# A change to a kernel

A Trainium2 kernel in raw Bass. Each change is traced through the code before it is run; then its result is given, and at the end why.

## The inputs

From the reference program:

~~~python
D_MODEL = 1024
BATCH = 1
SEQ = 256
DEPTH = 2
GRID_W = 64
CTX_LEN = 256
HEAD_DIM = 64
A_HEADS = (D_MODEL // HEAD_DIM) // 2
A_KV_HEADS = 2
A_WIDTH = A_HEADS * HEAD_DIM
B_HEADS = (D_MODEL // HEAD_DIM) // 2
B_WIDTH = B_HEADS * HEAD_DIM
DECAY_LORA = 64
ICLR_LORA = 64
GATE_LORA = 128
C_HEADS = D_MODEL // HEAD_DIM
C_KV_HEADS = 4
C_WIDTH = C_HEADS * HEAD_DIM
WINDOW = 128
Q_BLOCK = 128
D_FF = 2816
N_MOD = 9
ROPE_THETA = 10000.0
EPS = 1e-6
GN_EPS = 64e-5
NEG_BIG = -1e30
A_COLS = A_WIDTH + 2 * A_KV_HEADS * HEAD_DIM
A_SPLITS = (A_WIDTH, A_WIDTH + A_KV_HEADS * HEAD_DIM)
RWKV_COLS = 3 * B_WIDTH + 2 * DECAY_LORA + 2 * ICLR_LORA + GATE_LORA
RWKV_SPLITS = (B_WIDTH, 2 * B_WIDTH, 3 * B_WIDTH, 3 * B_WIDTH + 2 * DECAY_LORA,
               3 * B_WIDTH + 2 * DECAY_LORA + 2 * ICLR_LORA)
EVEN_COLS = A_COLS + RWKV_COLS
ODD_COLS = C_WIDTH + 2 * C_KV_HEADS * HEAD_DIM
ODD_SPLITS = (C_WIDTH, C_WIDTH + C_KV_HEADS * HEAD_DIM)
FN_GROUPS = 4
DA_HEADS = 4
def setup_inputs(seed=0):
    out = dict(first_inputs(seed))
    for name, value in second_inputs(seed + 1).items():
        if name != "x":
            out[name + "_2"] = value
    return out
def setup_inputs(seed=0):
    import zlib
    import numpy as np
    out = dict(_drawn_inputs(seed))
    spreads = {}
    factors = {'q_gain': 8.0,
     'k_gain': 8.0,
     'rwkv_w2': 4.224,
     'rwkv_k_k': 6.839,
     'rwkv_k_a': 4.961,
     'rwkv_gn_w': 8.0,
     'rwkv_gn_b': 8.0,
     'sink': 8.0,
     'g_mix_2': 8.0,
     'g_ffn_2': 6.708,
     'b_gate_2': 8.0,
     'lam_2': 4.88,
     'subln_g_2': 8.0,
     'rpb_2': 8.0,
     'conv_b_2': 7.06,
     'g_final_2': 2.846}
    for name, (base, spread) in spreads.items():
        noise = np.random.default_rng([zlib.crc32(name.encode()), seed]).standard_normal(out[name].shape)
        drawn = base * np.exp(spread * noise) if base else spread * noise
        out[name] = __import__('jax').numpy.asarray(drawn.astype(out[name].dtype))
    for name, factor in factors.items():
        out[name] = (out[name] * factor).astype(out[name].dtype)
    return out
~~~

## The kernel

This version passes the check below. Parts that the changes do not touch are left out, as marked.

~~~python
from contextlib import ExitStack
import math
import numpy as np
import concourse.bass as bass
from concourse import mybir
F32 = mybir.dt.float32
F32R = mybir.dt.float32r
ALU = mybir.AluOpType
ACT = mybir.ActivationFunctionType
AXX = mybir.AxisListType.X
P = 128
D = 1024
KD = 8
FF = 2816
KF = 22
NT = 512
EPS = 1e-6
GN_EPS = 64e-5
LAT = (0, 256)
CTX = (256, 512)
EB = math.exp(-0.5)
class Queue:
    def __init__(self, sem):
        self.sem = sem
        self.n = 0
        self.ops = []
        self.past = {}
    def wait(self, toks):
        for t in toks:
            if t is None:
                continue
            if isinstance(t, list):
                self.wait(t)
                continue
            s, v = t
            if self.past.get(id(s), 0) < v:
                self.past[id(s)] = v
                self.ops.append(lambda e, s=s, v=v: e.wait_ge(s, v))
    def put(self, fn, after=(), signal=True):
        self.wait(after)
        if signal:
            self.n += 1
            self.ops.append(lambda e: fn(e).then_inc(self.sem, 1))
            return (self.sem, self.n)
        self.ops.append(fn)
        return None
    def link(self, fn, after=()):
        return self.put(fn, [(self.sem, self.n)] + list(after))
    def now(self):
        return (self.sem, self.n)
    def replay(self, e):
        for f in self.ops:
            f(e)
CST = {}
# ... lines 55 to 62 left out
NCST = _at
NW = 28160
PAIR = 12288
XTRA = 26112
VEC = {}
# ... lines 68 to 74 left out
    VEC[_n] = (_at, _w)
    _at += _w
NVEC = _at
def constants():
    c = np.zeros((P, NCST), np.float32)
    def put(name, a):
        o, w = CST[name]
        a = np.asarray(a, np.float32)
        assert a.shape[1] == w, name
        c[:a.shape[0], o:o + w] = a
# ... lines 85 to 103 left out
    a1 = np.tile(np.repeat(ang, 2, axis=1), (1, 2)).T
# ... lines 105 to 107 left out
    a2 = np.tile(a2, (1, 2)).T
# ... lines 109 to 127 left out
    two = lambda a: np.tile(a, (2, 1))
# ... lines 129 to 137 left out
def program(nc, A, out, dbg=None):
    ctx = ExitStack()
    with ctx:
        def sb(name, shape):
            return ctx.enter_context(nc.sbuf_tensor(name, shape, F32))
        def sem(name):
            return ctx.enter_context(nc.semaphore(name))
        banks = [ctx.enter_context(nc.psum_tensor(f"bank{i}", [P, 512], F32)) for i in range(8)]
        PE, AC, DV, GP, SP = (Queue(sem("s_" + n)) for n in ("pe", "act", "dve", "pool", "sp"))
        X = sb("X", [P, KD, NT])
        with nc.sbuf_tensor("HF", [P, KD, NT], F32) as HF:
            pass
        HH = ctx.enter_context(nc.sbuf_tensor("HH", [P, KD, NT], F32R))
        with nc.sbuf_tensor("H", [P, KD, NT], F32) as H:
            pass
        HL = ctx.enter_context(nc.sbuf_tensor("HL", [P, KD, NT], F32R))
        NS = 3
        ring = [sb(f"ring{i}", [P, 4, 512]) for i in range(NS)]
        with nc.sbuf_tensor("W", [P, NW], F32) as W:
            pass
        WR = ctx.enter_context(nc.sbuf_tensor("WR", [P, NW], F32R))
        cst = sb("cst", [P, NCST])
        vec = sb("vec", [P, NVEC])
        MODS = [sb("MOD0", [P, 72, 2]), sb("MOD1", [P, 72, 2])]
        silc = sb("silc", [P, KD, 2])
# ... lines 163 to 168 left out
        s_skew = sem("s_skew")
# ... lines 170 to 172 left out
        def C(name, a=0, b=None, p0=0, p1=P):
            o, w = CST[name]
            return cst[p0:p1, o + a:o + (w if b is None else b)]
        def Vc(name, j=0, p0=0, p1=P):
            return vec[p0:p1, VEC[name][0] + j:VEC[name][0] + j + 1]
# ... lines 178 to 186 left out
        def pair(i):
            o = PAIR + 4096 * (plan[i][6] % 2)
            return [WR[:, o + 2048 * j:o + 2048 * j + 2048].rearrange("p (k c) -> p k c", k=4) for j in range(2)]
# ... lines 190 to 204 left out
        def split_ahead(upto):
            load_ahead()
            while st_["split"] < len(plan) and plan[st_["split"]][3] <= st_["epoch"]:
# ... lines 208 to 220 left out
                load_ahead()
        def slab(parts, kc, w, kind="split"):
            i = st_["i"]
            st_["i"] += 1
            if st_["planning"]:
                n = sum(p[5] == "split" for p in plan)
                plan.append((parts, kc, w, st_["epoch"], st_["raw_epoch"], kind, n))
                return i, None
            load_ahead()
            if kind == "raw":
                return i, raw_ready[i]
            split_ahead(plan[i][6])
# ... lines 233 to 235 left out
        def done_slab(i, tok):
            if plan[i][5] == "raw":
                freed[i] = tok
            else:
                pair_last[plan[i][6] % 2] = tok
        def release(raw=None):
            st_["epoch"] += 1
            if raw is not None:
                st_["raw_epoch"] += 1
                for i in range(NS):
                    freed[raw - i] = [PE.now(), DV.now(), AC.now()]
        bank_n = [0]
        bank_free = [None] * 8
        busy = set()
        def take():
            while True:
                b = bank_n[0] % 8
                bank_n[0] += 1
                if b not in busy:
                    return b
        def mm(o, l, r, start, stop, after=(), signal=False):
            return PE.put(lambda e: e.matmul(o, l, r, start=start, stop=stop, skip_group_check=True),
                          after, signal)
        def mm3(o, l, r, start, stop, after=(), signal=False):
            mm(o, l[0], r[0], start, False, after)
            mm(o, l[0], r[1], False, False)
            return mm(o, l[1], r[0], False, stop, (), signal)
        def lin(wt, groups, K, rhs, ntok, rhs_ready, consume, bg=None):
            for gi, cols in enumerate(groups):
                bs = [take() for _ in cols]
                busy.update(bs)
                k0 = 0
                while k0 < K:
                    kc = min(4, K - k0)
                    runs = []
                    for m, c in enumerate(cols):
                        if runs and runs[-1][0] + runs[-1][1] == c:
                            runs[-1][1] += P
                        else:
                            runs.append([c, P, m * P])
                    si, ready = slab([(wt[k0 * P:(k0 + kc) * P, c:c + w], 0, o) for c, w, o in runs],
                                     kc, P * len(cols))
                    hi, lo = pair(si)
                    PE.wait([ready])
                    tok = None
                    for m, b in enumerate(bs):
                        if k0 == 0:
                            PE.wait([bank_free[b]])
                        for k in range(kc):
                            last = k0 + k == K - 1
                            sig = last or (m == len(bs) - 1 and k == kc - 1)
                            rh, rl = rhs(k0 + k)
                            t = mm3(banks[b][:, 0:ntok], (hi[:, k, m * P:(m + 1) * P], lo[:, k, m * P:(m + 1) * P]),
                                    (rh[:, 0:ntok], rl[:, 0:ntok]), k0 + k == 0, last,
                                    [rhs_ready[k0 + k]] if rhs_ready else (), sig)
                            if last:
                                bank_free[b] = consume(gi, m, banks[b], t)
                                busy.discard(b)
                            if sig:
                                tok = t
                    done_slab(si, tok)
                    k0 += kc
                    if bg:
                        next(bg, None)
                        next(bg, None)
        def lin_tm(wt, c0, width, K, lhs, tiles, lhs_ready, consume):
            bs = [take() for _ in tiles]
            for k0 in range(0, K, 4):
                si, ready = slab([(wt[k0 * P:(k0 + 4) * P, c0:c0 + width], 0, 0)], 4, width)
                hi, lo = pair(si)
                PE.wait([ready])
                for m, b in enumerate(bs):
                    if k0 == 0:
                        PE.wait([bank_free[b]])
                    for k in range(4):
                        last = k0 + k == K - 1
                        sig = last or (m == len(bs) - 1 and k == 3)
                        lh, ll = lhs(k0 + k)
                        cs = slice(tiles[m] * P, (tiles[m] + 1) * P)
                        t = mm3(banks[b][:, 0:width], (lh[:, cs], ll[:, cs]), (hi[:, k, 0:width], lo[:, k, 0:width]),
                                k0 + k == 0, last, [lhs_ready[k0 + k]] if lhs_ready else (), sig)
                        if last:
                            bank_free[b] = consume(m, banks[b], t)
# ... lines 319 to 321 left out
        def lin_deep(wt, src, src_ready, ntok, consume):
            bs = [take() for _ in range(8)]
            free = [PE.now()] * 8
            rd = {}
            def part(k):
                q = k % 8
                t = act(HH[:, q, 0:ntok], src[:, k, 0:ntok], ACT.Copy, [src_ready[k], free[q]])
                rd[k] = tt(HL[:, q, 0:ntok], src[:, k, 0:ntok], HH[:, q, 0:ntok].bitcast(F32), ALU.subtract, [t])
            for k in range(4):
                part(k)
            for k0 in range(0, KF, 2):
# ... lines 333 to 335 left out
                    if k < KF:
                        part(k)
                hi, lo = pair(si)
                PE.wait([ready])
                for m, b in enumerate(bs):
                    if k0 == 0:
                        PE.wait([bank_free[b]])
                    for q in range(2):
                        k = k0 + q
                        cs = (2 * q + m // 4, slice((m % 4) * P, (m % 4) * P + P))
                        last = k == KF - 1
                        sig = last or (m == 7 and q == 1)
                        t = mm3(banks[b][:, 0:ntok], (hi[:, cs[0], cs[1]], lo[:, cs[0], cs[1]]),
                                (HH[:, k % 8, 0:ntok], HL[:, k % 8, 0:ntok]), k == 0, last, [rd[k]], sig)
                        if last:
                            bank_free[b] = consume(m, banks[b], t)
                free[k0 % 8] = free[(k0 + 1) % 8] = t
                done_slab(si, t)
        def chunks(c0, n, per=4):
            a = [c0 + P * i for i in range(n)]
            return [a[i:i + per] for i in range(0, n, per)]
        def act(o, i, f, after=(), **kw):
            return AC.link(lambda e: e.activation(o, i, f, **kw), after)
        def tt(o, a, b, op, after=(), q=None):
            return (q or DV).link(lambda e: e.tensor_tensor(o, a, b, op), after)
        def stt(o, a, s, b, op0, op1, after=()):
            return DV.link(lambda e: e.scalar_tensor_tensor(out=o, in0=a, scalar=s, in1=b, op0=op0, op1=op1), after)
        def ts(o, a, s1, s2, op0, op1=None, after=(), q=None):
            if op1 is None:
                return (q or DV).link(lambda e: e.tensor_scalar(o, a, s1, None, op0), after)
            return (q or DV).link(lambda e: e.tensor_scalar(o, a, s1, s2, op0, op1), after)
        def copy(o, a, after=(), q=None):
            return (q or DV).link(lambda e: e.tensor_copy(o, a), after)
        def recip(o, a, after=()):
            return DV.link(lambda e: e.reciprocal(o, a), after)
        def barrier():
            ts_ = [q.now() for q in (PE, AC, DV, GP)]
            for q in (PE, AC, DV, GP):
                q.wait(ts_)
            return ts_
        def debug(name, ap):
            if dbg is None or name not in dbg or st_["planning"]:
                return
            b = barrier()
            o = nc.dram_tensor("dbg_" + name, tuple(ap.shape), F32, kind="ExternalOutput").ap()
            dbg[name] = "dbg_" + name
            SP.wait(b)
            SP.wait([(s_cp[i], cp_n[i]) for i in range(4) if cp_n[i]])
            n_dbg[0] += 16
            SP.ops.append(lambda e: e.dma_start(o, ap).then_inc(s_dbg, 16))
            SP.ops.append(lambda e, v=n_dbg[0]: e.wait_ge(s_dbg, v))
            if all(v for k, v in dbg.items()):
                raise Stop
        n_dbg = [0]
        s_dbg = sem("s_dbg") if dbg is not None else None
        def wv(off, shape):
            n = 1
            for v in shape:
                n *= v
            v = W[:, off:off + n]
            if len(shape) == 2:
                v = v.rearrange("p (a b) -> p a b", a=shape[0])
            elif len(shape) == 3:
                v = v.rearrange("p (a b c) -> p a b c", a=shape[0], b=shape[1])
            return v
        tk_ = {}
        def load(dst, src, s):
            SP.ops.append(lambda e: e.dma_start(dst, src).then_inc(s, 16))
            return (s, 16)
        skew = nc.dram_tensor("skew", (16, 7, 64, 31), F32, kind="Internal").ap()
        t_skew = (s_skew, 256)
        t_vec, t_cst = (s_in[0], 16), (s_in[3], 16)
        def start():
            for q in (PE, AC, DV, GP, SP):
                q.n, q.ops, q.past = 0, [], {}
            st_.update(i=0, epoch=0, split=0, dma=0, raw_epoch=0)
            bank_n[0] = 0
            bank_free[:] = [None] * 8
            freed.clear()
            s_ring_n[:] = [0] * NS
            pair_last[:] = [None] * 2
            cp_n[:] = [0] * 4
            mod_n[:] = [0, 0]
            busy.clear()
            b_tok2[:] = [None, None]
            load(vec[:, :], A["vec"], s_in[0])
            t_x = load(X[:, :, 0:256], A["x"].rearrange("p (k n) -> p k n", k=KD), s_in[1])
            t_ctx = load(X[:, :, 256:512], A["ctx"].rearrange("p (k n) -> p k n", k=KD), s_in[2])
            load(cst[:, :], A["cst"], s_in[3])
            t_sink = load(bc[:, 0:16], A["sink"].partition_broadcast(P), s_in[4])
            t_lam = load(bc[:, 16:528], A["lam"].partition_broadcast(P), s_in[5])
            for h in range(16):
                rows = A["rpb"][h // 8, h % 8, 4 * 31:11 * 31].rearrange("(r o x) -> r o x", r=7, o=1)
                GP.ops.append(lambda e, h=h, rows=rows: e.dma_start(
                    skew[h], rows.to_broadcast([7, 64, 31])).then_inc(s_skew, 16))
            ins = [t_vec, t_cst, t_x, t_ctx, t_sink, t_lam]
            AC.wait(ins)
            DV.wait(ins)
            PE.wait([t_cst])
        def mod_columns(wt, nmod, bias, src, plan_, MOD):
            steps = nmod * 4
            place = [wv(PAIR + 8192 + 2048 * i, [8, 256]) for i in range(2)]
            used = [None, None]
            there = {}
            def fetch(q):
                if q < steps:
                    GP.wait([used[q % 2]])
                    mod_n[q % 2] += 16
                    GP.ops.append(lambda e: e.dma_start(
                        place[q % 2], wt[:, q * 256:(q + 1) * 256].rearrange("(k p) c -> p k c", p=P))
                        .then_inc(s_mod[q % 2], 16))
                    there[q] = (s_mod[q % 2], mod_n[q % 2])
            fetch(0)
            fetch(1)
            a = act(silc[:, :, :], vec[:, VEC[src][0]:VEC[src][0] + 16].rearrange("p (h k) -> p k h", h=2),
                    ACT.Silu, [t_vec, PE.now()])
            PE.wait([t_cst, a])
            for q in range(steps):
                b = take()
                PE.wait([there[q], bank_free[b]])
                for m in range(2):
                    for k in range(8):
                        t = mm(banks[b][:, 2 * m:2 * m + 2], place[q % 2][:, k, m * P:(m + 1) * P],
                               silc[:, k, :], k == 0, k == 7, (), m == 1 and k == 7)
                used[q % 2] = t
                fetch(q + 2)
                c = 2 * q
                o = VEC[bias][0] + c
                bv = vec[:, o:o + 2].rearrange("p (n o) -> p n o", o=1).to_broadcast([P, 2, 2])
                t = tt(MOD[:, c:c + 2, :], banks[b][:, 0:4].rearrange("p (n o) -> p n o", o=2), bv, ALU.add, [t])
                bank_free[b] = t
                idx = c // 8
                if c % 8 == 6 and idx in plan_:
                    kind, gain = plan_[idx]
                    m = MOD[:, idx * 8:idx * 8 + 8, :]
                    if kind == "half":
                        ts(m, m, 0.5, None, ALU.mult)
                    else:
                        ts(m, m, 1.0, None, ALU.add)
                        if gain:
                            o = VEC[gain][0]
                            g = vec[:, o:o + 8].rearrange("p (n o) -> p n o", o=1).to_broadcast([P, 8, 2])
                            tt(m, m, g, ALU.mult)
                yield
        def rstd(dst, bank, cols, scale, eps, tok):
            t = ts(dst, bank[:, 0:cols], scale, eps, ALU.mult, ALU.add, [tok])
            free = t
            t = act(dst, dst, ACT.Sqrt, [t])
            return recip(dst, dst, [t]), free
        def norm(ntok):
            b = take()
            rs = wv(25600, [512])
            xs = X
            b_tok = None
            for k in range(KD):
                s = wv(24576 + 512 * (k % 2), [512])
                a = act(s[:, 0:ntok], X[:, k, 0:ntok], ACT.Square, [b_tok2[k % 2], DV.now()])
                b_tok = mm(banks[b][:, 0:ntok], C("ones"), s[:, 0:ntok], k == 0, k == KD - 1,
                           [a, bank_free[b], t_cst], True)
                b_tok2[k % 2] = b_tok
            t, bank_free[b] = rstd(rs[:, 0:ntok], banks[b], ntok, 1.0 / D, EPS, b_tok)
            return rs, t
        b_tok2 = [None, None]
        MOD_ = [MODS[0]]
        def modnorm(ntok, i_shift, i_scale):
            MOD = MOD_[0]
            pe0 = PE.now()
            rs, t = norm(ntok)
            toks = []
            for k in range(KD):
                t = tt(H[:, k, 0:ntok], X[:, k, 0:ntok], rs[:, 0:ntok], ALU.mult, [pe0, t])
                for h, (a, z) in enumerate((LAT, CTX)):
                    if a < ntok:
                        u = act(H[:, k, a:z], H[:, k, a:z], ACT.Identity, [t],
                                scale=MOD[:, i_scale * 8 + k, h:h + 1], bias=MOD[:, i_shift * 8 + k, h:h + 1])
                u = act(HH[:, k, 0:ntok], H[:, k, 0:ntok], ACT.Copy)
                toks.append(tt(HL[:, k, 0:ntok], H[:, k, 0:ntok], HH[:, k, 0:ntok].bitcast(F32), ALU.subtract, [u]))
            return toks
        def split_h(n, ntok):
            r = []
            for k in range(n):
                u = act(HH[:, k, 0:ntok], H[:, k, 0:ntok], ACT.Copy)
                r.append(tt(HL[:, k, 0:ntok], H[:, k, 0:ntok], HH[:, k, 0:ntok].bitcast(F32), ALU.subtract, [u]))
            return r
        hr = lambda k: (HH[:, k, :], HL[:, k, :])
        def add_scaled(idx, c, bank, tok, ntok):
            MOD = MOD_[0]
            for h, (a, z) in enumerate((LAT, CTX)):
                if a < ntok:
                    t = stt(X[:, c, a:z], bank[:, a:z], MOD[:, idx * 8 + c, h:h + 1], X[:, c, a:z],
                            ALU.mult, ALU.add, [tok])
            return t
        def ffn(w_in, w_out, i0, ntok, bg=None):
            hk = modnorm(ntok, i0, i0 + 1)
            G = wv(0, [KF, 512])
            gt = {}
            sg = [wv(o, [512]) for o in (11264, 11776, XTRA, XTRA + 512)]
            sgf = [None] * 4
            held = {}
            def consume(gi, m, bank, tok):
                if m < 2:
                    i = (2 * gi + m) % 4
                    t = act(sg[i][:, 0:ntok], bank[:, 0:ntok], ACT.Silu, [tok, sgf[i]])
                    held[m] = (i, t)
                    return t
                i, t = held[m - 2]
                j = 2 * gi + m - 2
                t = tt(G[:, j, 0:ntok], sg[i][:, 0:ntok], bank[:, 0:ntok], ALU.mult, [tok, t])
                sgf[i] = t
                gt[j] = t
                return t
            groups = [[g * 256, g * 256 + P, FF + g * 256, FF + g * 256 + P] for g in range(11)]
            lin(w_in, groups, KD, hr, ntok, hk, consume, bg)
            for _ in bg or ():
                pass
            lin_deep(w_out, G, gt, ntok, lambda m, bank, tok: add_scaled(i0 + 2, m, bank, tok, ntok))
            barrier()
        def dcopy(dst, src, after):
            i = cp_i[0] % 4
            cp_i[0] += 1
            GP.wait([(s_cp[i], cp_n[i])] if cp_n[i] else [])
            GP.wait(after)
            cp_n[i] += 16
            GP.ops.append(lambda e: e.dma_start(dst, src).then_inc(s_cp[i], 16))
            return (s_cp[i], cp_n[i])
        def attention(units, base):
            n = len(units)
            Pb = [[wv(base + 1024 * i + 512 * j, [512]) for j in range(2)] for i in range(3)]
            PT = [wv(base + 3072 + 512 * i, [4, 128]) for i in range(2)]
            st = [small[:, 8 * i:8 * i + 8] for i in range(4)]
            S, R = {}, {}
            for i in range(n + 3):
                if i < n:
                    u = units[i]
                    S[i] = []
                    for q, ks, nk, bias, sink in u["S"]:
                        b = take()
                        for kap, c in ks:
                            w = kap.shape[1]
                            t = mm(banks[b][:, c:c + w], q, kap, True, True, [bank_free[b]], True)
                        S[i].append((b, t))
                if 0 <= i - 2 < n:
                    u = units[i - 2]
                    nkc = u["S"][0][2] // P
                    b = take()
                    for c in range(u.get("skip", 0), nkc):
                        t = mm(banks[b][:, c * P:(c + 1) * P], Pb[(i - 2) % 3][0][:, c * P:(c + 1) * P], C("ident"),
                               True, True, [bank_free[b], R[i - 2]["p"]], c == nkc - 1)
                    R[i - 2]["T"] = (b, t)
                if 0 <= i - 3 < n:
                    u = units[i - 3]
                    nkc = u["S"][0][2] // P
                    b = take()
                    dv = u["V"][0].shape[1]
                    p0 = u["p0"]
                    sk = u.get("skip", 0)
                    for c in range(sk, nkc):
                        t = mm(banks[b][p0:p0 + dv, 0:P], u["V"][c], PT[(i - 3) % 2][:, c, :], c == sk, c == nkc - 1,
                               [bank_free[b], R[i - 3]["pt"]], c == nkc - 1)
                    R[i - 3]["O"] = (b, t)
                if i < n:
                    u = units[i]
                    R[i] = {"e": []}
                    if "pre" in u:
                        u["pre"]()
                    for j, (q, ks, nk, bias, sink) in enumerate(u["S"]):
                        b, tok = S[i][j]
                        lo = u.get("lo", 0)
                        s = st[i % 4]
                        if bias is not None:
                            o, w = bias[1], bias[0].shape[-1]
                            tok = tt(banks[b][:, o:o + w], banks[b][:, o:o + w], bias[0], ALU.add, [tok])
# ... lines 608 to 652 left out
        def rope(x, rot, cs, sn, after, scr):
            b = take()
            t = mm(banks[b][:, 0:256], C(rot), x, True, True, [bank_free[b]] + after, True)
            t = tt(scr, banks[b][:, 0:256], C(sn), ALU.mult, [t])
            bank_free[b] = t
            tt(x, x, C(cs), ALU.mult)
            return tt(x, x, scr, ALU.add)
        def head_rstd(src, dst, n, width, scale, eps, ready, group):
            t = None
            for m in range(n):
                sq = wv(25088, [512])[:, 0:width]
                t = act(sq, src(m), ACT.Square, [ready, PE.now(), DV.now()])
                b = take()
                t = mm(banks[b][:, 0:width], C(group), sq, True, True, [t, bank_free[b]], True)
                t, bank_free[b] = rstd(dst(m), banks[b], width, scale, eps, t)
            return t
        def even_mixer():
# ... lines 670 to 673 left out
            VT = wv(3584, [4, 128])
            F = wv(4096, [15, 512])
# ... lines 676 to 680 left out
            def keep(dst):
                def f(gi, m, bank, tok):
                    return act(dst(gi, m), bank[:, 0:512], ACT.Copy, [tok])
                return f
# ... lines 685 to 688 left out
            def shift(gi, m, bank, tok):
                j = gi * 4 + m
                t = act(F[:, j, :], bank[:, 0:512], ACT.Identity, [tok, t_om], scale=om[:, j:j + 1])
                f2 = F[:, j, :].rearrange("p (h n) -> p h n", h=2)
                b2 = bank[:, 0:512].rearrange("p (h n) -> p h n", h=2)
                t = stt(f2[:, :, 1:256], b2[:, :, 0:255], Vc("mu0", j), f2[:, :, 1:256], ALU.mult, ALU.add, [t])
                return stt(f2[:, :, 0:255], b2[:, :, 1:256], Vc("mu1", j), f2[:, :, 0:255], ALU.mult, ALU.add, [t])
# ... lines 696 to 699 left out
            RS = wv(16384, [5, 512])
# ... lines 701 to 709 left out
            for kv in range(2):
                for e in range(2):
                    tk.append(dcopy(KDp[kv][64 * e:64 * e + 64, :], K1[64 * kv:64 * kv + 64, :], [t]))
            PE.wait(tk)
            debug("q", Q[:, :, :])
            debug("kd", W[:, 2560:3584])
            units = []
            for h in range(8):
                p0 = 64 * (h % 2)
                kd = KDp[h // 4][p0:p0 + 64, :]
                for qt in range(4):
                    c0, nk = (0, 512) if qt < 2 else (256, 256)
                    units.append(dict(
                        S=[(Q[p0:p0 + 64, h // 2, qt * P:(qt + 1) * P], [(kd[:, c0:c0 + nk], 0)], nk, None, None)],
                        V=[VT[:, c0 // P + c, 64 * (h // 4):64 * (h // 4) + 64] for c in range(nk // P)],
# ... lines 725 to 735 left out
        def rwkv(F, si, t_s2):
            w2s, a2s, g2s = (ring[si % NS][:, q, :] for q in range(3))
            KK = wv(0, [4, 512])
            AA = wv(PAIR, [2, 4, 512])
            LT = wv(PAIR + 4096, [2, 4, 512])
            KDR = wv(PAIR + 8192, [2, 4, 512])
# ... lines 742 to 744 left out
            t1 = act(F[:, 14, :], F[:, 14, :], ACT.Sigmoid)
            PE.wait([t_s2])
            for d in range(2):
                for i in range(4):
# ... lines 749 to 787 left out
            class Tile:
                def __init__(self):
                    self.f = tiles.pop(0)
                    self.v = self.f.rearrange("p (s c) -> p s c", s=8)
                    self.t = [None, None]
                def at(self, s, e):
                    return self.v[64 * e:64 * e + 64, s, :]
                def half(self, d, e):
                    return self.f[64 * e:64 * e + 64, 256 * d:256 * d + 256]
            names = ("D_ts D_st O_ts MS MI al be ka rho pi alt bet kat vt n nt aak n2 n2t "
                     "jd arb ark w1t w2 S U to").split()
            T = {n_: Tile() for n_ in names}
            I = lambda s, e: C("id64", p0=64 * e, p1=64 * e + 64)
            def b4(name):
                return C(name).rearrange("p (o c) -> p o c", o=1).to_broadcast([P, 4, 64])
# ... lines 803 to 812 left out
            def mm8(d, terms, after):
                bs = [take(), take()]
                after = list(after) + [bank_free[bs[0]], bank_free[bs[1]]]
                for s in range(4):
                    for e in range(2):
                        for q, (l, r) in enumerate(terms):
                            t = mm(banks[bs[e]][64 * e:64 * e + 64, 64 * s:64 * s + 64], l(4 * d + s, e),
                                   r(4 * d + s, e), q == 0, q == len(terms) - 1, after,
                                   s == 3 and e == 1 and q == len(terms) - 1)
                return d, bs, t
            def bank_half(bs, e):
                return banks[bs[e]][64 * e:64 * e + 64, 0:256]
            def ev_copy(dst, res, scale=None, after=()):
                d, bs, t = res
                snap = [t] + list(after)
                if scale is None:
                    a = copy(dst.half(d, 0), bank_half(bs, 0), snap)
                else:
                    a = ts(dst.half(d, 0), bank_half(bs, 0), scale, None, ALU.mult, None, snap)
                b = act(dst.half(d, 1), bank_half(bs, 1), ACT.Copy, snap, scale=1.0 if scale is None else scale)
                bank_free[bs[0]], bank_free[bs[1]] = a, b
                dst.t[d] = [a, b]
            def ev_mask(dst, res, mask, sign):
                d, bs, t = res
                for e in range(2):
                    a = stt(dst.half(d, e), bank_half(bs, e), sign, mask.half(d, e), ALU.mult, ALU.mult,
                            [t, bank_free[bs[e]]])
                    bank_free[bs[e]] = a
                dst.t[d] = [a]
            def ev_add(dst, res, other):
                d, bs, t = res
                for e in range(2):
                    a = tt(dst.half(d, e), bank_half(bs, e), other.half(d, e), ALU.add, [t, other.t[d]])
                    bank_free[bs[e]] = a
                dst.t[d] = [a]
            order = [[256 + 64 * c for c in range(4)] + [64 * c for c in range(4)],
                     [256 + 64 * c for c in (3, 2, 1, 0)] + [64 * c for c in (3, 2, 1, 0)]]
            Y = H[:, 4:8, :]
# ... lines 851 to 853 left out
                def tok(*names):
                    return [T[n_].t[d] for n_ in names]
                def dirv(name):
                    return T[name].f[:, 256 * d:256 * d + 256]
                idb = C("id64").rearrange("p (o c) -> p o c", o=1).to_broadcast([P, 4, 64])
                n, nt, n2, n2t, q, to, U, S = (T[x] for x in ("n", "nt", "n2", "n2t", "jd", "to", "U", "S"))
                def plus_identity():
                    q.t[d] = [tt(q.v[:, sl, :], nt.v[:, sl, :], idb, ALU.add, [nt.t[d], PE.now()])]
# ... lines 862 to 979 left out
        def odd_mixer():
# ... lines 981 to 984 left out
            VT = wv(5120, [4, 256])
# ... lines 986 to 1001 left out
            for m in range(8):
                t = rope(Q[:, m, :], "rot1", "cos1", "sin1", [t], scr)
            PE.wait(tk + [t])
            units = []
            for h in range(16):
                p0 = 64 * (h % 2)
                kv = h // 4
                for qt in range(2):
                    u = dict(
                        S=[(Q[p0:p0 + 64, h // 2, qt * P:(qt + 1) * P], [(KDp[kv][p0:p0 + 64, P:512], P)], 512,
                            (C("wmask"), P) if qt == 0 else None, bc[:, h:h + 1])],
                        V=[VT[:, c, 64 * kv:64 * kv + 64] for c in range(4)], skip=1,
# ... lines 1014 to 1029 left out
        def mixer2(l):
# ... lines 1031 to 1034 left out
            DB = wv(PAIR + 8192, [4, 512])
            NC = wv(PAIR + 8192, [4, 512])
            Q, K1, VT = wv(8192, [4, 512]), wv(10240, [4, 512]), wv(XTRA, [4, 512])
            BT = wv(PAIR + 4096, [8, 2, 256])
# ... lines 1039 to 1049 left out
            def keep(dst, n, scale=1.0):
                return lambda gi, m, bank, tok: act(dst[:, 4 * gi + m, 0:n], bank[:, 0:n], ACT.Copy, [tok],
                                                    scale=scale)
            def keep_tm(gi_m, bank, tok):
                return copy(VT[:, gi_m, :], bank[:, 0:512], [tok])
            def parts(j, dst, bank, tok):
                u = act(dst[0], bank, ACT.Copy, [tok, PE.now()])
                return tt(dst[1], bank, dst[0].bitcast(F32), ALU.subtract, [u])
            Sh = WR[:, 4096:6144].rearrange("p (k n) -> p k n", k=4)
            Sl = WR[:, 6144:8192].rearrange("p (k n) -> p k n", k=4)
            Y = wv(0, [8, 512])
# ... lines 1061 to 1064 left out
                    def gate(gi, m, bank, tok):
                        return act(sgt[m][:, 0:nq], bank[:, 0:nq], ACT.Sigmoid, [tok, sgf[m]],
                                   bias=Vc(f"bg{l}", 8 * bi + 4 * g + m))
                    def mix(gi, m, bank, tok):
                        y = Y[:, 4 * g + m, 0:nq]
                        if bi == 0:
                            t = tt(y, sgt[m][:, 0:nq], bank[:, 0:nq], ALU.mult, [tok, AC.now()])
                            sgf[m] = t
                            return t
                        f = tt(sgt[m][:, 0:nq], sgt[m][:, 0:nq], bank[:, 0:nq], ALU.mult, [tok, AC.now()])
                        sgf[m] = tt(y, y, sgt[m][:, 0:nq], ALU.add)
                        return f
                    lin(wi, chunks(3584 + 1024 * bi + 512 * g, 4), KD, hr, nq, None, gate)
                    lin(wb, chunks(512 * g, 4), 4, lambda k: (Sh[:, k, :], Sl[:, k, :]), nq, ready, mix)
            U = wv(8192, [4, 512])
# ... lines 1080 to 1083 left out
            for g in range(4):
                for sg_ in range(nq // 256):
                    UC = wv(10240 + 512 * (i % 2), [2, 256])
# ... lines 1087 to 1092 left out
                    b = take()
                    PE.wait([bank_free[b], t])
                    for n_ in range(2):
                        for q, tab in enumerate(("cn", "sn")):
# ... lines 1097 to 1111 left out
            for m in range(4):
                t = rope(Q[:, m, 0:256], "rot2", "cos2", "sin2", [t], scr)
                t = rope(K1[:, m, 0:256], "rot2", "cos2", "sin2", [t], scr)
            PE.wait([t])
            units = []
            for h in range(4):
                for qt in range(nq // P):
                    c0, nk = (0, 512) if qt < 2 else (256, 256)
                    units.append(dict(
                        S=[(Q[64 * m:64 * m + 64, h, qt * P:(qt + 1) * P], [(K1[64 * m:64 * m + 64, h, c0:c0 + nk], 0)],
                            nk, None, None) for m in range(2)],
                        V=[VT[:, c0 // P + c, P * h:P * h + P] for c in range(nk // P)],
# ... lines 1124 to 1141 left out
            for h in range(8):
                for qr in range(4):
# ... lines 1144 to 1146 left out
                    SP.wait([t_skew] + bar)
                    SP.ops.append(lambda e, dst=dst, src=src, h=h: e.dma_start(dst, src).then_inc(s_bt[h], 16))
            units = []
            for h in range(8):
                p0 = 64 * (h % 2)
                for qt in range(nq // P):
                    c0, nk = (0, 512) if qt < 2 else (256, 256)
                    u = dict(
                        S=[(Q[p0:p0 + 64, h // 2, qt * P:(qt + 1) * P], [(K1[p0:p0 + 64, h // 2, c0:c0 + nk], 0)],
                            nk, (BT[:, h, qt, :], 0) if qt < 2 else None, None)],
                        V=[VT[:, c0 // P + c, 64 * h:64 * h + 64] for c in range(nk // P)],
                        out=NC[p0:p0 + 64, h // 2, qt * P:(qt + 1) * P], p0=p0)
                    if qt == 0:
                        u["pre"] = lambda h=h: tt(BT[:, h, :, :], BT[:, h, :, :],
                                                  C("nmask").rearrange("p (a b) -> p a b", a=2), ALU.add,
                                                  [(s_bt[h], 64 * (l + 1))])
                    units.append(u)
            attention(units, PAIR)
            barrier()
# ... lines 1166 to 1173 left out
            for k in range(8):
                u = act(HH[:, k, 0:nq], Y[:, k, 0:nq], ACT.Copy)
                r.append(tt(HL[:, k, 0:nq], Y[:, k, 0:nq], HH[:, k, 0:nq].bitcast(F32), ALU.subtract, [u]))
            lin(A["w_out"][l], chunks(0, 8), KD, hr, nq, r,
                lambda gi, m, bank, tok: add_scaled(2, gi * 4 + m, bank, tok, nq))
            barrier()
        def conv_ffn(l, ntok, bg=None):
            hk = modnorm(ntok, 3, 4)
            G = wv(0, [KF, 512])
            gt = {}
# ... lines 1184 to 1187 left out
            def consume(gi, m, bank, tok):
                j = 2 * gi + m if m < 2 else KF + 2 * gi + m - 2
                i = (4 * gi + m) % 6
                o = cv[i][:, 0:ntok]
                t = act(o, bank[:, 0:ntok], ACT.Identity, [tok, cvf[i]], scale=Vc(f"cw{l}1", j), bias=Vc(f"cb{l}", j))
                o2 = o.rearrange("p (h n) -> p h n", h=ns)
                b2 = bank[:, 0:ntok].rearrange("p (h n) -> p h n", h=ns)
                stt(o2[:, :, 1:256], b2[:, :, 0:255], Vc(f"cw{l}0", j), o2[:, :, 1:256], ALU.mult, ALU.add, [t])
                t = stt(o2[:, :, 0:255], b2[:, :, 1:256], Vc(f"cw{l}2", j), o2[:, :, 0:255], ALU.mult, ALU.add)
                if m < 2:
                    ta[m] = (i, act(o, o, ACT.Silu, [t]))
                else:
                    ia, tka = ta[m - 2]
                    g = tt(G[:, j - KF, 0:ntok], cv[ia][:, 0:ntok], o, ALU.mult, [tka])
                    cvf[ia] = cvf[i] = g
                    gt[j - KF] = g
                return t
            groups = [[g * 256, g * 256 + P, FF + g * 256, FF + g * 256 + P] for g in range(11)]
            lin(A["w_up"][l], groups, KD, hr, ntok, hk, consume, bg)
            for _ in bg or ():
                pass
            lin_deep(A["w_down"][l], G, gt, ntok, lambda m, bank, tok: add_scaled(5, m, bank, tok, ntok))
            barrier()
        def gain_norm(dst, gain):
            rs, t = norm(256)
            for k in range(KD):
                stt(dst[:, k, 0:256], X[:, k, 0:256], Vc(gain, k), rs[:, 0:256], ALU.mult, ALU.mult, [t])
            barrier()
        PLAN9 = {1: ("one", None), 4: ("one", None), 7: ("one", None), 2: ("half", None), 8: ("half", None)}
        def body():
            mods = [mod_columns(A["w_mod"][l], 9, f"b_mod{l}", "cc", PLAN9, MODS[l]) for l in range(2)]
            mods += [mod_columns(A["w_ada"][l], 6, f"b_ada{l}", "cc2",
                                 {1: ("one", f"g_mix{l}"), 4: ("one", f"g_ffn{l}")}, MODS[l]) for l in range(2)]
            MOD_[0] = MODS[0]
            for _ in range(12):
                next(mods[0])
            ffn(A["ffn_in"][0, 0], A["ffn_out"][0, 0], 0, NT, mods[0])
            debug("x1", X[:, :, :])
            even_mixer()
            debug("x2", X[:, :, :])
            ffn(A["ffn_in"][0, 1], A["ffn_out"][0, 1], 6, NT, mods[1])
            debug("x3", X[:, :, :])
            MOD_[0] = MODS[1]
            ffn(A["ffn_in"][1, 0], A["ffn_out"][1, 0], 0, NT)
            debug("x3b", X[:, :, :])
            odd_mixer()
            debug("x4", X[:, :, 0:256])
            ffn(A["ffn_in"][1, 1], A["ffn_out"][1, 1], 6, 256, mods[2])
            gain_norm(X, "fgain")
            debug("x5", X[:, :, 0:256])
            t = dcopy(X[:, :, 256:512], A["ctx2"].rearrange("p (k n) -> p k n", k=KD), barrier())
            AC.wait([t])
            DV.wait([t])
            for l in range(2):
                MOD_[0] = MODS[l]
                mixer2(l)
                debug(f"m{l}", X[:, :, :])
                conv_ffn(l, NT if l == 0 else 256, mods[3] if l == 0 else None)
                debug(f"c{l}", X[:, :, :])
            gain_norm(H, "gfin")
# ... lines 1248 to 1257 left out
        SP.wait([t_skew] + [(s_cp[i], cp_n[i]) for i in range(4)])
        if dbg is not None:
            DV.link(lambda e: e.tensor_copy(H[:, :, 0:256], X[:, :, 0:256]))
            SP.wait([DV.now()])
        SP.ops.append(lambda e: e.dma_start(out.rearrange("p (k n) -> p k n", k=KD), H[:, :, 0:256]).then_inc(s_out, 16))
        SP.ops.append(lambda e: e.wait_ge(s_out, 16))
        block = ctx.enter_context(nc.Block())
        @block.sync
        def _(e):
            SP.replay(e)
        @block.tensor
        def _(e):
            PE.replay(e)
        @block.scalar
        def _(e):
            AC.replay(e)
        @block.vector
        def _(e):
            DV.replay(e)
        @block.gpsimd
        def _(e):
            GP.replay(e)
def arrays_of(i):
    f = {k: np.ascontiguousarray(v) for k, v in i.items()}
    def fm(v):
        return v.reshape(-1, P).T
    def xt(v):
        return np.ascontiguousarray(v.T.reshape(KD, P, -1).transpose(1, 0, 2).reshape(P, -1))
# ... lines 1286 to 1303 left out
    vec = np.concatenate([vecs[n] for n in VEC], axis=1)
# ... lines 1305 to 1315 left out
def kernel(**inputs):
# ... lines 1317 to 1322 left out
    for n, v in a.items():
        feeds[f"in_{n}"] = v
        aps[n] = nc.dram_tensor(f"in_{n}", v.shape, _mybir.dt.from_np(v.dtype), kind="ExternalInput").ap()
    out = nc.dram_tensor("out_0", (P, 2048), _mybir.dt.float32, kind="ExternalOutput").ap()
# ... lines 1327 to 1331 left out
~~~

## The check

Each version is built for the chip and then run in the instruction-level simulator with its race detector on. The run must end, and the outputs must be finite and agree with the reference within bounds. A version can fail by a data race, a semaphore race, a deadlock, NaN or inf, wrong values, a read of memory that it has not written, or a refusal by the build. The simulator fills memory that was never written with NaN and refuses most reads of bytes that still belong to an earlier tile.

## Change 1, to the kernel above

~~~diff
--- before.py
+++ after.py
@@ -289,6 +289,7 @@
                                     (rh[:, 0:ntok], rl[:, 0:ntok]), k0 + k == 0, last,
                                     [rhs_ready[k0 + k]] if rhs_ready else (), sig)
                             if last:
+                                sum_squares(1)
                                 bank_free[b] = consume(gi, m, banks[b], t)
                                 busy.discard(b)
                             if sig:
@@ -348,6 +349,7 @@
                         t = mm3(banks[b][:, 0:ntok], (hi[:, cs[0], cs[1]], lo[:, cs[0], cs[1]]),
                                 (HH[:, k % 8, 0:ntok], HL[:, k % 8, 0:ntok]), k == 0, last, [rd[k]], sig)
                         if last:
+                            sum_squares(1, bs[0])
                             bank_free[b] = consume(m, banks[b], t)
                 free[k0 % 8] = free[(k0 + 1) % 8] = t
                 done_slab(si, t)
@@ -417,6 +419,7 @@
             cp_n[:] = [0] * 4
             mod_n[:] = [0, 0]
             busy.clear()
+            sq_.update(todo=[], k=0, bank=None)
             b_tok2[:] = [None, None]
             load(vec[:, :], A["vec"], s_in[0])
             t_x = load(X[:, :, 0:256], A["x"].rearrange("p (k n) -> p k n", k=KD), s_in[1])
@@ -424,19 +427,19 @@
             load(cst[:, :], A["cst"], s_in[3])
             t_sink = load(bc[:, 0:16], A["sink"].partition_broadcast(P), s_in[4])
             t_lam = load(bc[:, 16:528], A["lam"].partition_broadcast(P), s_in[5])
-            for h in range(16):
-                rows = A["rpb"][h // 8, h % 8, 4 * 31:11 * 31].rearrange("(r o x) -> r o x", r=7, o=1)
-                GP.ops.append(lambda e, h=h, rows=rows: e.dma_start(
-                    skew[h], rows.to_broadcast([7, 64, 31])).then_inc(s_skew, 16))
             ins = [t_vec, t_cst, t_x, t_ctx, t_sink, t_lam]
             AC.wait(ins)
             DV.wait(ins)
+            GP.wait(ins)
             PE.wait([t_cst])
         def mod_columns(wt, nmod, bias, src, plan_, MOD):
             steps = nmod * 4
             place = [wv(PAIR + 8192 + 2048 * i, [8, 256]) for i in range(2)]
+            acc = [wv(24576 + 512 * i, [2, 256]) for i in range(2)]
             used = [None, None]
+            summed = [None, None]
             there = {}
+            sums = {}
             def fetch(q):
                 if q < steps:
                     GP.wait([used[q % 2]])
@@ -448,59 +451,86 @@
             fetch(0)
             fetch(1)
             a = act(silc[:, :, :], vec[:, VEC[src][0]:VEC[src][0] + 16].rearrange("p (h k) -> p k h", h=2),
-                    ACT.Silu, [t_vec, PE.now()])
-            PE.wait([t_cst, a])
-            for q in range(steps):
-                b = take()
-                PE.wait([there[q], bank_free[b]])
-                for m in range(2):
-                    for k in range(8):
-                        t = mm(banks[b][:, 2 * m:2 * m + 2], place[q % 2][:, k, m * P:(m + 1) * P],
-                               silc[:, k, :], k == 0, k == 7, (), m == 1 and k == 7)
-                used[q % 2] = t
-                fetch(q + 2)
-                c = 2 * q
-                o = VEC[bias][0] + c
-                bv = vec[:, o:o + 2].rearrange("p (n o) -> p n o", o=1).to_broadcast([P, 2, 2])
-                t = tt(MOD[:, c:c + 2, :], banks[b][:, 0:4].rearrange("p (n o) -> p n o", o=2), bv, ALU.add, [t])
-                bank_free[b] = t
-                idx = c // 8
-                if c % 8 == 6 and idx in plan_:
-                    kind, gain = plan_[idx]
-                    m = MOD[:, idx * 8:idx * 8 + 8, :]
-                    if kind == "half":
-                        ts(m, m, 0.5, None, ALU.mult)
-                    else:
-                        ts(m, m, 1.0, None, ALU.add)
-                        if gain:
-                            o = VEC[gain][0]
-                            g = vec[:, o:o + 8].rearrange("p (n o) -> p n o", o=1).to_broadcast([P, 8, 2])
-                            tt(m, m, g, ALU.mult)
+                    ACT.Silu, [t_vec, DV.now(), GP.now()])
+            for q in range(steps + 1):
+                if q < steps:
+                    sums[q] = []
+                    for h in range(2):
+                        o = acc[q % 2][:, h, :]
+                        ts(o, place[q % 2][:, 0, :], silc[:, 0, h:h + 1], None, ALU.mult, None,
+                           [there[q], a, summed[q % 2]] + b_tok2)
+                        for k in range(1, 8):
+                            t = stt(o, place[q % 2][:, k, :], silc[:, k, h:h + 1], o, ALU.mult, ALU.add)
+                        sums[q].append(t)
+                    used[q % 2] = sums[q]
+                    fetch(q + 2)
+                if q > 0:
+                    c = 2 * (q - 1)
+                    b = take()
+                    PE.wait([bank_free[b], t_cst] + sums[q - 1])
+                    for m in range(2):
+                        for h in range(2):
+                            t = mm(banks[b][:, 2 * m + h:2 * m + h + 1],
+                                   acc[(q - 1) % 2][:, h, m * P:(m + 1) * P], C("ones", 0, 1), True, True, (),
+                                   m == 1 and h == 1)
+                    summed[(q - 1) % 2] = t
+                    o = VEC[bias][0] + c
+                    bv = vec[:, o:o + 2].rearrange("p (n o) -> p n o", o=1).to_broadcast([P, 2, 2])
+                    t = tt(MOD[:, c:c + 2, :], banks[b][:, 0:4].rearrange("p (n o) -> p n o", o=2), bv,
+                           ALU.add, [t])
+                    bank_free[b] = t
+                    idx = c // 8
+                    if c % 8 == 6 and idx in plan_:
+                        kind, gain = plan_[idx]
+                        m = MOD[:, idx * 8:idx * 8 + 8, :]
+                        if kind == "half":
+                            ts(m, m, 0.5, None, ALU.mult)
+                        else:
+                            ts(m, m, 1.0, None, ALU.add)
+                            if gain:
+                                o = VEC[gain][0]
+                                g = vec[:, o:o + 8].rearrange("p (n o) -> p n o", o=1).to_broadcast([P, 8, 2])
+                                tt(m, m, g, ALU.mult)
                 yield
         def rstd(dst, bank, cols, scale, eps, tok):
             t = ts(dst, bank[:, 0:cols], scale, eps, ALU.mult, ALU.add, [tok])
             free = t
             t = act(dst, dst, ACT.Sqrt, [t])
             return recip(dst, dst, [t]), free
+        def square(k, ntok, tok):
+            s = wv(24576 + 512 * (k % 2), [512])
+            sq_["todo"].append((k, s[:, 0:ntok], act(s[:, 0:ntok], X[:, k, 0:ntok], ACT.Square,
+                                                     [tok, b_tok2[k % 2]])))
+            sq_["k"] = k + 1
+        def sum_squares(lag, b=None):
+            while len(sq_["todo"]) > lag:
+                k, s, a = sq_["todo"].pop(0)
+                if k == 0:
+                    sq_["bank"] = take() if b is None else b
+                    busy.add(sq_["bank"])
+                b = sq_["bank"]
+                b_tok2[k % 2] = mm(banks[b][:, 0:s.shape[1]], C("ones"), s, k == 0, k == KD - 1,
+                                   [a, bank_free[b], t_cst], True)
         def norm(ntok):
-            b = take()
             rs = wv(25600, [512])
-            xs = X
-            b_tok = None
-            for k in range(KD):
-                s = wv(24576 + 512 * (k % 2), [512])
-                a = act(s[:, 0:ntok], X[:, k, 0:ntok], ACT.Square, [b_tok2[k % 2], DV.now()])
-                b_tok = mm(banks[b][:, 0:ntok], C("ones"), s[:, 0:ntok], k == 0, k == KD - 1,
-                           [a, bank_free[b], t_cst], True)
-                b_tok2[k % 2] = b_tok
-            t, bank_free[b] = rstd(rs[:, 0:ntok], banks[b], ntok, 1.0 / D, EPS, b_tok)
+            for k in range(sq_["k"], KD):
+                square(k, ntok, DV.now())
+                sum_squares(1)
+            sum_squares(0)
+            b = sq_["bank"]
+            busy.discard(b)
+            sq_["k"] = 0
+            t, bank_free[b] = rstd(rs[:, 0:ntok], banks[b], ntok, 1.0 / D, EPS, b_tok2[1])
             return rs, t
+        sq_ = {"todo": [], "k": 0, "bank": None}
         b_tok2 = [None, None]
         MOD_ = [MODS[0]]
-        def modnorm(ntok, i_shift, i_scale):
+        def modnorm(ntok, i_shift, i_scale, before=None):
             MOD = MOD_[0]
             pe0 = PE.now()
             rs, t = norm(ntok)
+            if before:
+                before()
             toks = []
             for k in range(KD):
                 t = tt(H[:, k, 0:ntok], X[:, k, 0:ntok], rs[:, 0:ntok], ALU.mult, [pe0, t])
@@ -524,9 +554,10 @@
                 if a < ntok:
                     t = stt(X[:, c, a:z], bank[:, a:z], MOD[:, idx * 8 + c, h:h + 1], X[:, c, a:z],
                             ALU.mult, ALU.add, [tok])
+            square(c, ntok, t)
             return t
-        def ffn(w_in, w_out, i0, ntok, bg=None):
-            hk = modnorm(ntok, i0, i0 + 1)
+        def ffn(w_in, w_out, i0, ntok, bg=None, before=None):
+            hk = modnorm(ntok, i0, i0 + 1, before)
             G = wv(0, [KF, 512])
             gt = {}
             sg = [wv(o, [512]) for o in (11264, 11776, XTRA, XTRA + 512)]
@@ -1219,9 +1250,14 @@
             mods += [mod_columns(A["w_ada"][l], 6, f"b_ada{l}", "cc2",
                                  {1: ("one", f"g_mix{l}"), 4: ("one", f"g_ffn{l}")}, MODS[l]) for l in range(2)]
             MOD_[0] = MODS[0]
-            for _ in range(12):
-                next(mods[0])
-            ffn(A["ffn_in"][0, 0], A["ffn_out"][0, 0], 0, NT, mods[0])
+            def first():
+                for _ in range(9):
+                    next(mods[0])
+            ffn(A["ffn_in"][0, 0], A["ffn_out"][0, 0], 0, NT, mods[0], first)
+            for h in range(16):
+                rows = A["rpb"][h // 8, h % 8, 4 * 31:11 * 31].rearrange("(r o x) -> r o x", r=7, o=1)
+                GP.ops.append(lambda e, h=h, rows=rows: e.dma_start(
+                    skew[h], rows.to_broadcast([7, 64, 31])).then_inc(s_skew, 16))
             debug("x1", X[:, :, :])
             even_mixer()
             debug("x2", X[:, :, :])
~~~

### Trace

1. Hunks in diff order.
- `lin`: `sum_squares(1)` before `consume` at each group's last matmul; PE queue, one extra PSUM bank.
- `lin_deep`: `sum_squares(1, bs[0])`; reuses the first output bank.
- `start`: resets `sq_`; drops the 16 skew DMAs from the head of the GP queue; adds `GP.wait(ins)`.
- `mod_columns`: weights times `silc` now summed on DVE into `acc` (W 24576..25600), then four one-column matmuls with a ones column; tokens `summed` and `sums`, one extra trip.
- `norm` is split into `square`, `sum_squares` and a flush; `modnorm` gains `before`.
- `add_scaled` calls `square`; `ffn` gains `before`.
- `body`: `first` runs 9 trips after the norm; the skew DMAs move behind the first ffn.

2. `sum_squares` in `lin`, for a `w_out` call with chunks of four. At m=0 and m=1 `todo` holds 0 and 1 entries, so nothing pops. After `consume` of m=1 it holds squares 0 and 1. At m=2 square 0 pops, `take()` gives a bank outside `busy`, and the matmul waits `[a, bank_free[b], t_cst]`. Bank 2's final matmul is already issued, and its token `t` was saved before the call, so `consume` and `done_slab` still get the right token. Can group 1 take the sum's bank? `busy.add(sq_["bank"])` keeps it out; four banks of the other seven remain.

3. Scratch slot reuse. `square(k)` writes slot k%2. Before it, `todo` was cut to one entry (k-1), so the matmul of k-2 exists and `b_tok2[k % 2]` is its token. The same holds in `norm`, where `sum_squares(1)` follows each square. After c=7 entries 6 and 7 remain; `sum_squares(0)` in `norm` flushes them. The last has k=7, slot 1, and `rstd` waits `b_tok2[1]`, the stop matmul. Correct.

4. `lin_deep`: eight takes with no `busy` marks. Could a held sum bank make them return a duplicate? Each printed caller runs `modnorm` first, and `norm` does `busy.discard(b)`; the mod columns never enter `busy`, and `lin` discards its own. So eight distinct banks come back. In the last trip m=0 finishes both q before m=1, and `bank_free[bs[0]]` is its DVE evacuation. At m=2 the sum starts in `bs[0]` after waiting that token. No later output matmul uses `bs[0]`. No accumulation group is open there for the start flag to clear.

5. Is the sum always over the right X and width? After ffn(0,0) at 512 comes `even_mixer`; after ffn(1,1) at 256 comes `gain_norm`, `norm(256)`. That writes X, but `sq_["k"]` is 0 again, so `mixer2(0)` squares afresh after the ctx2 copy. `conv_ffn(0)` has NT and `conv_ffn(1)` 256, followed by `mixer2(1)` and `gain_norm(H)`. mixer2's out projection uses `nq`. The calls inside `even_mixer` and `odd_mixer` are left out, as is nq's definition; the one visible `w_out` call visits c=0..7 once. X is not written between the residual add and the flush on printed lines.

6. Does AC read X complete? `square` takes `t`, the last `stt`; `DV.put` via `link` chains the first half before it. The square's read is followed in `gain_norm` by a DVE write of X behind `recip`, which waits Sqrt on AC, itself chained after the squares.

7. `mod_columns`, values. `acc[p,h,col]` = sum over k of place[p,k,col]*silc[p,k,h]. The matmul with lhsT [128,128] and a [128,1] ones column gives, on partition col, the sum over p. It lands in column 2m+h, and the view `(n o) -> n o` with o=2 reads [m,h], matching `MOD[:, c:c + 2, :]`. Is "ones" exactly 1? `constants` is partly left out, but `norm` scales by 1.0 / D after it, which fits ones. Four start/stop groups share a bank at disjoint columns; by the Trainium skill's PSUM page a start clears bits and not data, and nothing accumulates afterwards.

8. Trips. q=0: DVE sums block 0, fetch(2) waits `used[0]`; no matmul. q=1: sums block 1 into acc 1; matmuls read acc 0, `summed[0]` set. q=2: DVE waits `summed[0]` before acc 0 is rewritten. q=17: the same with slot 1 and `summed[1]` from q=16. q=36: no sum, only c=70, columns 70 and 71. `there[q]` is waited by DVE before the reads, and fetch(q+2) waits both h sums, so each `s_mod` semaphore has one DMA in flight. All 72 columns are filled.

9. `first`: nine trips q=0..8 finish c=0..14, so columns 0..15. At c=14, c%8 is 6 and idx 1 gets its plus one. `modnorm` reads indices 0 and 1 only. Its ACT ops wait the `tt` queued after those DVE writes. Index 2 is needed in `lin_deep`, after the bg is drained: 28 nexts finish the work and lin offers 44.

10. acc and the square slots are the same bytes. Is either direction open? DVE's first write waits `+ b_tok2`, the norm's last two matmuls; `before()` runs after the full norm. In the other direction, `square(0)` waits only `b_tok2` and its DVE token, not `summed`. But that `stt` waited the `lin_deep` final matmul, later on PE than every acc read since the generator was drained first. The TensorE page says matmuls complete in program order, so the chain closes. G ends at 11264, the pair area at 20480, place at 24576, `rs` begins at 25600: no overlap.

11. Scratch in the out projections of mixers: pair uses 12288..20480, Y in mixer2 0..4096. Earlier PE readers of 24576.. precede the matmul whose token `stt` waits; DVE and ACT users are in their own linked queues. The rwkv tile positions and any GP users are left out.

12. `silc` is rewritten by the next generator after `DV.now()`, and its only readers are now DVE. The activation waits `t_vec`. MODS rows written in the background are not those read by ACT in that ffn.

13. Skew. Sixteen DMAs of 16 reach 256 = `t_skew`. The only printed skew wait before use is mixer2's `SP.wait([t_skew] + bar)`, emitted much later. `GP.wait(ins)` waits six loads issued on SP with no dependency on GP. Every new wait refers to an earlier emitted instruction, so no cycle can form.

14. Operand legality: `tensor_scalar` and `scalar_tensor_tensor` take [P,1] fp32 scalars and [P,256] SBUF operands on DVE; the matmuls are fp32 into a bank. The moving width of 1 is within the 512 limit.

15. Weighing: no printed fault. The riskiest new access is `square` writing over acc's bytes, closed by the `stt` token that waited `lin_deep`'s last matmul. Next is the unmarked eight-bank take, closed by `busy.discard(b)`. The remainder of doubt is in the left-out mixer lines. The forecast is a pass.

Verdict before the run: it passes the check (chance of passing: 86 in 100).

### Result

The version passed the check.

## Why change 1 passed

A near version failed with a data race:

~~~text
RaceCondition: Single-core race (core 0)
WRITE(W) without proper synchronization with prior op READ(W) which is PE instruction #1713, but this WRITE is only synchronized with PE instructions through #1706.
Prior Instruction I-2907 :  PE Matmult wait:S[s_dve]>=715 out=[dt.float32@bank1_set:[[512, 128], [1, 512]]] in=[dt.float32@W_set+24576:[[28160, 128], [1, 512]], dt.float32@cst_set+128:[[4480, 128], [1, 128]]] start_tensor_calc=True stop_tensor_calc=False tile_size=(128, 128) tile_position=(0, 0)  update:S[s_pe]++1
[cut]
~~~

From that version to this one:

~~~diff
--- before.py
+++ after.py
@@ -290,7 +290,7 @@
                                     [rhs_ready[k0 + k]] if rhs_ready else (), sig)
                             if last:
+                                sum_squares(1)
                                 bank_free[b] = consume(gi, m, banks[b], t)
                                 busy.discard(b)
-                                sum_squares(3)
                             if sig:
                                 tok = t
@@ -350,6 +350,6 @@
                                 (HH[:, k % 8, 0:ntok], HL[:, k % 8, 0:ntok]), k == 0, last, [rd[k]], sig)
                         if last:
+                            sum_squares(1, bs[0])
                             bank_free[b] = consume(m, banks[b], t)
-                            sum_squares(3, bs[0])
                 free[k0 % 8] = free[(k0 + 1) % 8] = t
                 done_slab(si, t)
~~~

The tight place is the two-slot scratch for the squares. `square(k, ...)` writes slot `k % 2` on ACT and guards it only with `[tok, b_tok2[k % 2]]`. That token protects the previous square only if its ones-matmul has already been emitted. `sum_squares(1)` before `consume` ensures this: at output 2 it pops square 0, whose matmul sets `b_tok2[0]`, and only then does `consume` emit square 2 into slot 0.

With `sum_squares(3)` after `consume`, nothing pops until four squares are queued. Square 2 then takes a stale `b_tok2[0]`, and the matmul of square 0 is emitted only after output 3. The message fits: the prior read is a PE matmult on `W_set+24576` with `start_tensor_calc=True`, which is the sum's first term. The write is synchronized through #1706 and the read is #1713. In `lin_deep` an output's last trip has two k steps of three matmuls, six in all, and the sum matmul comes seventh. This matches likely square 2, ordered behind output 2 only. The message does not name the writer.

The deciding rule comes from the code: entries left pending plus the new one may not exceed the two slots, because a wait covers only a token already recorded.

On a chip. No chip run of this version is shown, and a pass in the simulator leaves that open.

The trace in hindsight. The forecast was right. Step 3 decided it: with `todo` cut to one entry before `consume`, the matmul of k-2 exists when square k is emitted. The near version's message confirms that hazard. Step 15 ranked the `acc` overlap of step 10 as riskiest, while the demonstrated fault lay in step 3's slot reuse. 37 trips less 9 leave 28, `lin` offers 11 x 2 x 2 = 44, and the skew count is 16 x 16 = 256. The pass settles, for the simulator, the doubts in steps 5 and 11 over left-out mixer lines, and step 7's inference that "ones" holds 1.

To carry over. When a change defers the reads of a rotating scratch buffer, count the entries still pending as each new write is emitted. Check that the slot's token already belongs to the read of the data being overwritten, not to an older one.
